# A change to a kernel

A Trainium2 kernel in raw Bass. Each change is traced through the code before it is run; then its result is given, and at the end why.

## The inputs

From the reference program:

~~~python
D_MODEL = 1024
BATCH = 1
SEQ = 256
DEPTH = 2
GRID_W = 64
CTX_LEN = 256
Q_BLOCK = 128
EPS = 1e-6
ROPE_BASE = 10000.0
N_MOD = 6
SC_WIDTH = D_MODEL // 2
SC_IN = 3 * SC_WIDTH
SC_KERNEL = 3
MLA_V = 128
MLA_NOPE = 128
MLA_ROPE = 64
MLA_HEADS = (D_MODEL - SC_WIDTH) // MLA_V
MLA_Q_RANK = 3 * D_MODEL // 8
MLA_KV_RANK = D_MODEL // 4
EVEN_IN = SC_IN + MLA_Q_RANK + MLA_KV_RANK + MLA_ROPE
MLA_SCALE = (MLA_NOPE + MLA_ROPE) ** -0.5
DIFF_WIDTH = 3 * D_MODEL // 4
DIFF_HEAD = 64
DIFF_HEADS = DIFF_WIDTH // (2 * DIFF_HEAD)
DIFF_SCALE = DIFF_HEAD ** -0.5
FNET_WIDTH = D_MODEL - DIFF_WIDTH
FNET_GROUPS = 4
FNET_GROUP_DIM = FNET_WIDTH // FNET_GROUPS
ODD_IN = 3 * DIFF_WIDTH + FNET_WIDTH
D_FF = ((8 * D_MODEL // 3 + 127) // 128) * 128
N_EXPERTS = 8
TOP_K = 2
kernel_name = 'hybrid_diffusion_conv_mla_diffattn_fnet_moe'
_drawn_inputs = setup_inputs
def setup_inputs(seed: int = 0) -> dict:
    key = jax.random.key(seed)
    ks = iter(list(jax.random.split(key, 32)))
    ne, no = (DEPTH + 1) // 2, DEPTH // 2
    D, F, E = D_MODEL, D_FF, N_EXPERTS
    def nrm(shape, std):
        return std * jax.random.normal(next(ks), shape, jnp.float32)
    def gain(shape):
        return 1.0 + nrm(shape, 0.02)
    return {
        'x': nrm((BATCH, SEQ, D), 1.0),
        'c': nrm((BATCH, D), 1.0),
        'ctx': nrm((BATCH, CTX_LEN, D), 1.0),
        'c_ctx': nrm((D,), 1.0),
        'ev_mod_w': nrm((ne, D, N_MOD * D), 0.5 * D ** -0.5),
        'ev_mod_b': nrm((ne, N_MOD * D), 0.02),
        'ev_norm_g': gain((ne, 4, D)),
        'ev_w_in': nrm((ne, D, EVEN_IN), D ** -0.5),
        'ev_conv_w': nrm((ne, SC_KERNEL, SC_WIDTH), SC_KERNEL ** -0.5),
        'ev_q_norm_g': gain((ne, MLA_Q_RANK)),
        'ev_w_uq': nrm((ne, MLA_Q_RANK, MLA_HEADS * (MLA_NOPE + MLA_ROPE)), MLA_Q_RANK ** -0.5),
        'ev_kv_norm_g': gain((ne, MLA_KV_RANK)),
        'ev_w_ukv': nrm((ne, MLA_KV_RANK, MLA_HEADS * (MLA_NOPE + MLA_V)), MLA_KV_RANK ** -0.5),
        'ev_w_out': nrm((ne, D, D), D ** -0.5),
        'ev_ffn_gate': nrm((ne, D, F), D ** -0.5),
        'ev_ffn_up': nrm((ne, D, F), D ** -0.5),
        'ev_ffn_down': nrm((ne, F, D), F ** -0.5),
        'od_mod_w': nrm((no, D, N_MOD * D), 0.5 * D ** -0.5),
        'od_mod_b': nrm((no, N_MOD * D), 0.02),
        'od_norm_g': gain((no, 4, D)),
        'od_w_in': nrm((no, D, ODD_IN), D ** -0.5),
        'od_lambda': nrm((no, 4, DIFF_HEAD), 0.1),
        'od_subln_g': gain((no, 2 * DIFF_HEAD)),
        'od_w_out': nrm((no, D, D), D ** -0.5),
        'od_router': nrm((no, D, E), D ** -0.5),
        'od_exp_gate': nrm((no, E, D, F), D ** -0.5),
        'od_exp_up': nrm((no, E, D, F), D ** -0.5),
        'od_exp_down': nrm((no, E, F, D), F ** -0.5),
    }
def setup_inputs(seed=0):
    import zlib
    import numpy as np
    out = dict(_drawn_inputs(seed))
    spreads = {}
    factors = {'ev_q_norm_g': 4.879, 'ev_kv_norm_g': 7.227, 'od_subln_g': 4.159}
    for name, (base, spread) in spreads.items():
        noise = np.random.default_rng([zlib.crc32(name.encode()), seed]).standard_normal(out[name].shape)
        drawn = base * np.exp(spread * noise) if base else spread * noise
        out[name] = __import__('jax').numpy.asarray(drawn.astype(out[name].dtype))
    for name, factor in factors.items():
        out[name] = (out[name] * factor).astype(out[name].dtype)
    return out
~~~

## The kernel

This version passes the check below. Parts that the changes do not touch are left out, as marked.

~~~python
import math
from contextlib import ExitStack
import concourse.bass as bass
import numpy as np
from concourse import mybir
ALU = mybir.AluOpType
ACT = mybir.ActivationFunctionType
AX = mybir.AxisListType
F32 = mybir.dt.float32
F32R = mybir.dt.float32r
I32 = mybir.dt.int32
P = 128
D = 1024
KD = D // P
TL = 256
T = 512
# ... lines 17 to 21 left out
QR, KVR = 3, 2
# ... lines 23 to 27 left out
PIECE = 2048
N_MOD = 48
MOD_FIRST, MOD_WIN = 8, 18
WIN = 9
# ... lines 32 to 35 left out
JOINT = 4
M_WOUT, M_GU, M_DOWN, M_OIN, M_OOUT, MAIN = 9, 13, 35, 46, 56, 60
MOE_STREAM = 2 + NE * PER_EXPERT + AHEAD
EARLY_SLOTS = 3
OIN_COLUMNS = (0, 1, 2, 9, 3, 4, 5, 6, 7, 8)
SLOTS = 11
SPLITS = 3
def s_win(p):
    return MOD_FIRST + 3 * p
def s_mod(n):
    if n < MOD_FIRST:
        return n
    m = n - MOD_FIRST
    return MOD_FIRST + 3 * (m // 2) + 1 + m % 2 if m < MOD_WIN else MOD_FIRST + WIN + MOD_WIN + m - MOD_WIN
def s_main(i):
    if M_OIN <= i < M_OOUT:
        i = M_OIN + OIN_COLUMNS[i - M_OIN]
    return s_win(i) if i < WIN else S_WOUT + i - WIN
NORM_MODS, ATT_MODS, OUT_MODS, GAP_MODS = 12, 31, 35, 40
# ... lines 55 to 61 stand in the diff
            + mods(GAP_MODS + 6, N_MOD) + main(M_OIN + 4, MAIN))
# ... lines 63 to 68 stand in the diff
               ("qn", QR), ("kvn", KVR), ("subln", 1), ("lam", 4), ("router", 64)):
    VEC[_n] = (_at, _w)
    _at += _w
NVEC = _at
N_E1, N_Q, N_KV, N_EYL, N_EYC, N_E2L, N_E2C, N_EFL, N_EFC, N_O1L, N_O1C, N_OY, N_O2 = range(13)
LATENT, CONTEXT, ALL = (0, TL), (TL, T), (0, T)
NORM_DIM = {N_Q: QR * P, N_KV: KVR * P}
NORM_COLS = {N_EYL: LATENT, N_E2L: LATENT, N_EYC: CONTEXT, N_E2C: CONTEXT, N_EFL: LATENT, N_EFC: CONTEXT, N_O1L: LATENT,
             N_O1C: CONTEXT, N_OY: LATENT, N_O2: LATENT}
NORM_BANK = {N_EYC: 5, N_E2C: 5, N_EFC: 5, N_O1C: 5}
def each(n, count=KD):
    return [(n, k) for k in range(count)]
# ... lines 81 to 83 left out
SQ_ORDER = (each(N_E1) + each(N_Q, QR) + each(N_KV, KVR) + [(EY[h], p) for p, h in OUT_UNITS[:6]] + each(N_E2L)[:6]
            + [(N_EYC, 2)] + each(N_E2L)[6:] + [(N_EYC, 3)] + each(N_E2C) + each(N_EFL) + each(N_EFC)
            + each(N_O1L) + each(N_O1C) + each(N_OY) + each(N_O2))
T_ORDER = (each(N_E1) + each(N_Q, QR) + each(N_KV, KVR) + each(N_EYL)
           + [e for k in range(KD) for e in ((N_E2L, k), (N_EYC, k))] + each(N_E2C)
           + each(N_EFL) + each(N_EFC)[:2] + each(N_O1L) + each(N_EFC)[2:] + each(N_O1C) + each(N_OY))
ROOTS = [N_E1, N_Q, N_KV, N_EYL, N_E2L, N_EYC, N_E2C, N_EFL, N_EFC, N_O1L, N_O1C, N_OY, N_O2]
SQ_AT, T_AT, ROOT_AT = ({e: i for i, e in enumerate(order)} for order in (SQ_ORDER, T_ORDER, ROOTS))
# ... lines 92 to 104 left out
def rinv_free(n):
    lo, hi = NORM_COLS.get(n, ALL)
    older = [p for p in ROOTS[:ROOT_AT[n]] if NORM_COLS.get(p, ALL)[0] < hi and lo < NORM_COLS.get(p, ALL)[1]]
    return max([0] + [i + 1 for e, i in T_AT.items() if e[0] in older])
def sums_free(n):
    older = [ROOT_AT[p] + 1 for p in ROOTS[:ROOT_AT[n]] if bank_of(p) == bank_of(n)]
    return max([0] + older)
EVACS = ([("w", p) for p in range(WIN)] + [("o", u) for u in range(8)] + [("gu", u) for u in range(6)]
         + [("g", m) for m in range(3, NF)] + [("i", p) for p in range(10)] + [("t", p) for p in range(4)])
EVAC_AT = {e: i for i, e in enumerate(EVACS)}
def evac_by(e):
    kind, i = e
    return "dve" if kind in ("g", "gu") or kind == "w" and 2 <= i < 6 else "act"
def evac_banks(e):
    kind, i = e
    if kind in ("o", "gu"):
# ... lines 121 to 128 left out
    for kind, first, count in (("w", 0, WIN), ("g", M_GU, NF), ("i", M_OIN, 10), ("t", M_OOUT, 4)):
# ... lines 130 to 132 left out
    order = []
# ... lines 134 to 148 left out
def build(nc, x_d, vec_d, cst_d, rope_d, dft_d, uq_d, ukv_d, w_d, out_d):
    sent = nc.dram_tensor("sent", (NE * SLOTS_OF, D), F32).ap()
    back = nc.dram_tensor("back", (NE * SLOTS_OF, D), F32).ap()
    with ExitStack() as ctx:
# ... lines 153 to 155 left out
        def sem(name):
            if name not in sems:
                sems[name] = ctx.enter_context(nc.semaphore(name))
            return sems[name]
        ps = ctx.enter_context(nc.psum_tensor("ps", [P, 8, 512], F32))
        raw = sb("raw", [P, SLOTS * PIECE + 2 * (JOINT - 1)])
        wh = sb("wh", [P, SPLITS, PIECE], F32R)
        wl = sb("wl", [P, SPLITS, PIECE], F32R)
        ah = sb("ah", [P, KD, T], F32R)
        al = sb("al", [P, KD, T], F32R)
# ... lines 166 to 168 left out
        cst = sb("cst", [P, 5, P])
# ... lines 170 to 172 left out
        mod0 = sb("mod0", [P, 48, 2])
        mod1 = sb("mod1", [P, 48, 2])
        scl = sb("scl", [P, 2, 4, KD, 2])
# ... lines 176 to 210 left out
        xn = area(8192, KD, T)
# ... lines 212 to 238 left out
        xeh, xel = (a[:, 4:6, :].rearrange("p a b -> p (a b)").rearrange("p (k s) -> p k s", k=KD) for a in (ah, al))
# ... lines 240 to 244 left out
        def vc(name, a=0, b=None):
            o, w = VEC[name]
            return vec[:, o + a:o + (w if b is None else b)]
        router = vc("router").rearrange("p (k e) -> p k e", k=KD)
        lower = vc("mod_b0", 0, 64).rearrange("p (a b) -> p a b", a=NE)
        router_shift, shift_logits = vc("mod_b0", 64, 72), vc("mod_b0", 72, 80)
        diag = sq[:, :, :].rearrange("p a (b c) -> p (a b) c", c=P)
        def eight(at):
            return small[:, at:at + 16].rearrange("p (t e) -> p t e", t=2)
        L, ex, picked, rank = eight(16), eight(32), eight(48), eight(64)
# ... lines 255 to 261 stand in the diff
        sq_ready, ssq_done, root_ready, rinv_ready, t_ready = map(
            sem, ("sq_ready", "ssq_done", "root_ready", "rinv_ready", "t_ready"))
        consts_set = sem("consts_set")
        mod_h, mod_hi, mod_lo, res_done = map(sem, ("mod_h", "mod_hi", "mod_lo", "res_done"))
        mod_used = sem("mod_used")
        cond_ready, modv_ready, scales_ready = map(sem, ("cond_ready", "modv_ready", "scales_ready"))
        SENT = 4
        class Pass:
            def __init__(self, no):
                self.no = no
                self.J = PIECES * no
                self.used = MAIN + PIECES * no
# ... lines 274 to 284 stand in the diff
        def slot(n):
            return raw[:, n * PIECE:(n + 1) * PIECE]
        block = ctx.enter_context(nc.Block())
# ... lines 288 to 298 stand in the diff
                    heads = uq_d.rearrange("p k (h c) -> p k h c", h=HEADS)
                    for k in range(QR):
                        sp.dma_start(uq[:, k, 0:512].rearrange("p (h c) -> p h c", h=HEADS), heads[:, k, :, 0:P]
                                     ).then_inc(sem("uq_loaded"), 16)
                        sp.dma_start(uq[:, k, 512:768].rearrange("p (h c) -> p h c", h=HEADS), heads[:, k, :, P:192]
                                     ).then_inc(sem("uq_loaded"), 16)
                    sp.dma_start(ukv, ukv_d).then_inc(sem("ukv_loaded"), 16)
                if (kind, i) == ("main", M_OIN + 5):
# ... lines 307 to 320 stand in the diff
                    sp.wait_ge(w_lo, MAIN - EARLY_SLOTS + j + 1)
                if j == EARLY_SLOTS + 1:
                    sp.wait_ge(sem("o_lo"), DH)
                if j == EARLY_SLOTS:
                    sp.wait_ge(res_done, RES_BEFORE[N_O2])
                if j == SLOTS - 1:
                    sp.wait_ge(sem("tok_f32"), len(tok_parts))
                if j == SLOTS - 2:
                    sp.wait_ge(sem("first_ps"), 2)
                    sp.wait_ge(sem("rows_moved"), 16 * SENT)
                sp.dma_start(slot(j), w_d[S_MOE + j]).then_inc(landed[j], 16)
            def load(J, turns, first):
                with sp.Fori(0, turns) as e:
                    for r in range(PER_EXPERT):
                        sp.wait_ge(w_lo, PER_EXPERT * e + (MAIN + J + r - SLOTS + 1))
                        sp.dma_start(slot((J + r) % SLOTS),
                                     w_d[bass.ds(PER_EXPERT * e + (S_MOE + first + r), 1)].rearrange("o p n -> (o p) n")
                                     ).then_inc(landed[(J + r) % SLOTS], 16)
                for i in range(first + PER_EXPERT * turns, PIECES):
                    J_i = J - first + i
                    sp.wait_ge(w_lo, MAIN + J_i - SLOTS + 1)
                    at = i if i < PIECES - 1 else i + 2
                    sp.dma_start(slot(J_i % SLOTS), w_d[S_MOE + at]).then_inc(landed[J_i % SLOTS], 16)
            load(SLOTS, NE - 1, SLOTS)
            sp.wait_ge(sem("count_ready"), 1)
            most = sp.value_load(cnt[0:1, 0:1], min_val=0, max_val=TL)
            with sp.If(most > P):
                sp.wait_ge(sem("out_ready"), 16)
                load(PIECES, NE - 1, 0)
                sp.wait_ge(sem("out_ready"), 32)
            for n in range(4):
                t, at = n // 2, 4 * (n % 2)
                sp.wait_ge(sem("out_ready"), 4 * n + 4)
                sp.dma_start(out_d[:, at:at + 4, t * P:(t + 1) * P], out_x[:, at:at + 4, t * P:(t + 1) * P]).then_inc(sem("stored"), 16)
            sp.wait_ge(sem("stored"), 16 * 4)
        @block.scalar
        def _(act):
            chain = [0]
            def link(ins):
                chain[0] += 1
                ins.then_inc(sem("act_chain"), 1)
                act.wait_ge(sem("act_chain"), chain[0])
            done = [0]
            def split(upto):
                while done[0] <= min(upto, MAIN - 1):
                    s = done[0]
                    act.wait_ge(*ring_landed("main", s))
                    if s == WIN - 1:
                        act.wait_ge(sem("key_doubled"), 1)
                    if s >= SPLITS:
                        act.wait_ge(w_used, s - SPLITS + 1)
                    for h in range(2):
                        act.activation(wh[:, s % SPLITS, half(h)], slot(ring_slot("main", s))[:, half(h)], ACT.Copy
                                       ).then_inc(w_hi, 1)
                    done[0] += 1
            squared = [0]
            def square(n, k, src):
# ... lines 378 to 382 left out
                W = int(np.prod(src.shape[1:]))
                act.activation(sq[:, j % 2, 0:W], src, ACT.Square).then_inc(sq_ready, 1)
# ... lines 385 to 390 left out
            def root(n):
                cols = cols_of(n)
                assert ROOT_AT[n] == rooted[0]
                rooted[0] += 1
                act.wait_ge(ssq_done, last_sq(n))
                if rinv_free(n):
                    act.wait_ge(t_ready, rinv_free(n))
                act.activation(rinv[:, cols], ps[:, bank_of(n), 0:cols.stop - cols.start], ACT.Ln, bias=eps[:, 0:1],
                               scale=1.0 / NORM_DIM.get(n, D)).then_inc(root_ready, 1)
                act.wait_ge(root_ready, ROOT_AT[n] + 1)
                act.activation(rinv[:, cols], rinv[:, cols], ACT.Exp, scale=-0.5).then_inc(rinv_ready, 1)
            def modulate(n, layer, which, shift, k, b):
                modv = (mod0, mod1)[layer]
                act.wait_ge(t_ready, T_AT[n, k] + 1)
                hs = halves_of(n)
                for i, c in enumerate(hs):
                    act.activation(b[:, i * TL:(i + 1) * TL], b[:, i * TL:(i + 1) * TL], ACT.Identity,
                                   bias=modv[:, shift + k, c:c + 1], scale=scl[:, layer, which, k, c:c + 1]).then_inc(mod_h, 1)
                act.wait_ge(mod_h, MOD_H_BEFORE[n] + len(hs) * (k + 1))
                act.activation(ah[:, k, cols_of(n)], b[:, 0:len(hs) * TL], ACT.Copy).then_inc(mod_hi, 1)
            act.wait_ge(vecs_loaded, 16)
            act.wait_ge(sem("cond_cleared"), 1)
            act.activation(condP[:, 2 * (JOINT - 1):].rearrange("p (k m) -> p k m", k=KD)[:, :, 0:2], vc("cond").rearrange("p (k c) -> p k c", k=KD), ACT.Silu).then_inc(cond_ready, 1)
            act.preload_act_table_set(LN_EXP)
            def rows(q):
                act.wait_ge(mod_used, JOINT * q + JOINT)
                if q >= 2:
                    act.wait_ge(sem("mod_cols"), q - 1)
# ... lines 419 to 435 stand in the diff
                if evac_by(("w", p)) == "dve":
                    continue
                act.wait_ge(w_used, p + 1)
                bank = 2 * (p % 2)
                dst = {0: (b_gate[:, 0, :], b_gate[:, 1, :]), 1: (b_gate[:, 2, :], b_gate[:, 3, :]),
                       6: (zq[:, 0, :], zq[:, 1, :]), 7: (zq[:, 2, :], zkv[:, 0, :]),
                       8: (zkv[:, 1, :], k_pe)}[p]
# ... lines 443 to 445 left out
            squares(N_Q, lambda k: zq[:, k, :], chunks=range(QR))
            squares(N_KV, lambda k: zkv[:, k, :], chunks=range(KVR))
            root(N_Q)
            for c in range(HEADS):
                act.wait_ge(sem("conv_ready"), c + 1)
                act.activation(ah[:, c, :], b_gate[:, c, :], ACT.Copy).then_inc(sem("conv_hi"), 1)
            root(N_KV)
            rows(2)
# ... lines 454 to 495 left out
            def out_unit(u):
                p, h = OUT_UNITS[u]
                if h:
                    act.wait_ge(w_used, M_WOUT + p + 1)
# ... lines 500 to 507 left out
            def gu_half(u):
                m, h = GU_UNITS[u]
                if h:
                    act.wait_ge(w_used, M_GU + m + 1)
# ... lines 512 to 553 left out
            def hidden_hi(f):
                if f >= 2:
                    if f % 2 == 0:
                        act.wait_ge(sem("f_used"), f // 2)
                    else:
                        act.wait_ge(w_used, M_DOWN + (f - 1) // 2)
                act.wait_ge(evac_dve, evacs(hidden_evac(f), "dve"))
                act.activation(sh[:, f % 2, :], hid[:, f, :], ACT.Copy).then_inc(sem("hid_hi"), 1)
            for m in range(3, NF):
# ... lines 563 to 567 left out
                act.wait_ge(w_used, s + 1)
# ... lines 569 to 576 left out
            act.wait_ge(w_used, M_DOWN + NF // 2)
# ... lines 578 to 588 left out
            def project(p):
                act.wait_ge(w_used, M_OIN + p + 1)
# ... lines 591 to 679 left out
            for h in range(DH):
# ... lines 681 to 683 left out
                act.activation(ah[:, h, 0:TL], o_o[:, h, :], ACT.Copy).then_inc(sem("o_hi"), 1)
            def first_split(j):
                act.wait_ge(landed[j], 16 * (early_landings[j] + 1))
                act.wait_ge(w_used, MAIN - SPLITS + j + 1)
                for h in range(2):
                    act.activation(wh[:, j, half(h)], slot(j)[:, half(h)], ACT.Copy).then_inc(w_hi, 1)
            for p in range(4):
# ... lines 691 to 696 left out
                act.wait_ge(w_used, s + 1)
# ... lines 698 to 703 left out
            for k in range(KD):
                squares(N_O2, lambda k: x[:, k, 0:TL], lambda k: act.wait_ge(res_done, 4 * KD + k + 1), chunks=(k,))
                act.activation(scaled_x[:, k, :], x[:, k, 0:TL], ACT.Copy, scale=scl[:, 1, 2, k, 0:1]).then_inc(sem("x_scaled"), 1)
# ... lines 707 to 719 left out
            def gathered(count):
                act.wait_ge(sem("xe_ps"), count)
                act.activation(xeh[:, :, :].rearrange("p a b -> p (a b)"),
                               ps[:, 6:8, :].rearrange("p a b -> p (a b)"), ACT.Copy).then_inc(sem("xe_h"), 1)
            def experts(no):
                at = Pass(no)
                def split_next(e, j):
                    J = at.J + j
                    act.wait_ge(landed[J % SLOTS], 3 * 16 * e + 16 * (early_landings[J % SLOTS] + J // SLOTS + 1))
                    act.wait_ge(w_used, PER_EXPERT * e + at.used + max(j - SPLITS + 1, 0))
                    for h in range(2):
                        act.activation(wh[:, J % SPLITS, piece_half(h)], slot(J % SLOTS)[:, piece_half(h)], ACT.Copy).then_inc(w_hi, 1)
                def silu(g, used):
                    act.wait_ge(w_used, used)
# ... lines 734 to 739 left out
                def result(e, pieces, banks):
                    if banks == 2:
                        act.wait_ge(w_used, PER_EXPERT * e + at.used + 2 + pieces)
# ... lines 743 to 759 left out
                if no:
                    act.wait_ge(w_lo, MAIN + at.J)
# ... lines 762 to 799 left out
        def _(dve):
            chain = [0]
            def link(ins):
                chain[0] += 1
                ins.then_inc(sem("dve_chain"), 1)
                dve.wait_ge(sem("dve_chain"), chain[0])
            done = [0]
            def split(upto):
                while done[0] <= min(upto, MAIN - 1):
                    s = done[0]
                    for h in range(2):
                        dve.wait_ge(w_hi, 2 * s + h + 1)
                        ins = dve.tensor_tensor(wl[:, s % SPLITS, half(h)], slot(ring_slot("main", s))[:, half(h)],
                                                wh[:, s % SPLITS, half(h)].bitcast(F32), ALU.subtract)
                    ins.then_inc(w_lo, 1)
                    done[0] += 1
            def inverse(n):
                dve.wait_ge(rinv_ready, ROOT_AT[n] + 1)
# ... lines 818 to 822 left out
            def normed(n, src, dst, k):
                counted(n, k, dve.tensor_tensor(dst, src, rinv[:, cols_of(n)], ALU.mult))
            def normed_stream(n, k):
                b = tmp[k % 2][:, 0:len(halves_of(n)) * TL]
                if MOD_BEFORE[n] + k >= 2:
                    dve.wait_ge(mod_lo, MOD_BEFORE[n] + max(k - 1, 0))
                normed(n, x[:, k, cols_of(n)], b, k)
            def low(n, k):
                dve.wait_ge(mod_hi, MOD_BEFORE[n] + k + 1)
                dve.tensor_tensor(al[:, k, cols_of(n)], tmp[k % 2][:, 0:len(halves_of(n)) * TL],
                                  ah[:, k, cols_of(n)].bitcast(F32), ALU.subtract).then_inc(mod_lo, 1)
# ... lines 834 to 843 left out
            def residual_add(n, layer, which, k, b):
                dve.wait_ge(t_ready, T_AT[n, k] + 1)
                for i, c in enumerate(halves_of(n)):
                    dve.scalar_tensor_tensor(
                        out=x[:, k, c * TL:(c + 1) * TL], in0=b[:, i * TL:(i + 1) * TL],
                        scalar=scl[:, layer, which, k, c:c + 1], in1=x[:, k, c * TL:(c + 1) * TL],
                        op0=ALU.mult, op1=ALU.add).then_inc(res_done, 1)
            def residual(n, src, layer, which):
                inverse(n)
                W = len(halves_of(n))
# ... lines 854 to 860 left out
            def flat(v):
                return v.rearrange("p a b -> p (a b)")
            def take_modulation(layer, lo, hi):
                split_quads = lambda v: v.rearrange("p (i a m) -> p i a m", a=2, m=4 * JOINT)
                modv = split_quads((mod0, mod1)[layer][:, 2 * lo:2 * hi, :].rearrange("p n s -> p (n s)"))
                bias = split_quads(vc(f"mod_b{layer}", 4 * lo, 4 * hi))
                c0 = 256 + 48 * layer + 2 * lo
                for a in range(2):
                    part = ps[:, 6 + a, c0:c0 + 2 * (hi - lo)].rearrange("p (i m) -> p i m", m=4 * JOINT)
                    link(dve.tensor_tensor(modv[:, :, a, :], part, bias[:, :, a, :], ALU.add))
            def scale_pre(layer, which, chunk):
                modv = (mod0, mod1)[layer]
                return dve.scalar_tensor_tensor(out=flat(scl[:, layer, which, :, :]), in0=flat(modv[:, chunk:chunk + KD, :]),
                                                scalar=1.0, in1=vc(f"norm{layer}", 16 * which, 16 * which + 16),
                                                op0=ALU.add, op1=ALU.mult)
            def scale_post(layer, which, chunk):
                modv = (mod0, mod1)[layer]
                return dve.tensor_tensor(flat(scl[:, layer, which, :, :]), flat(modv[:, chunk:chunk + KD, :]),
                                         vc(f"norm{layer}", 16 * which, 16 * which + 16), ALU.mult)
            dve.memset(condP, 0.0).then_inc(sem("cond_cleared"), 1)
            dve.memset(eps[:, :], EPS).then_inc(consts_set, 1)
            link(dve.memset(flat(area(4096, HEADS * 2, 258)), 0.0))
            dve.wait_ge(vecs_loaded, 16)
            lam = vc("lam").rearrange("p (a b) -> p a b", b=2)
            dve.tensor_tensor(small[0:64, 0:2], lam[0:64, :, 0], lam[0:64, :, 1], ALU.mult).then_inc(sem("lam_prod"), 1)
            dve.wait_ge(sem("cst_loaded"), 16)
            link(dve.tensor_tensor(pick_rows, ident[:, 0:2 * JOINT], ident[:, 32:32 + 2 * JOINT], ALU.add))
            link(dve.tensor_tensor(pick_rows, pick_rows, ident[:, 64:64 + 2 * JOINT], ALU.add))
            dve.tensor_tensor(pick_rows, pick_rows, ident[:, 96:96 + 2 * JOINT], ALU.add).then_inc(sem("pick_ready"), 1)
            dve.wait_ge(sem("lam_exp"), 1)
# ... lines 891 to 907 stand in the diff
                if c == 0:
                    dve.wait_ge(evac_dve, evacs(("w", 8), "dve"))
                    dve.wait_ge(evac_act, evacs(("w", 1), "act"))
                if c >= 2:
                    dve.wait_ge(sem("conv_ready"), c - 1)
                link(dve.tensor_scalar(t, cu[:, c, :, 1:257], w(1), None, ALU.mult))
                for j in (0, 2):
                    link(dve.scalar_tensor_tensor(out=t, in0=cu[:, c, :, j:j + 256], scalar=w(j), in1=t,
                                                  op0=ALU.mult, op1=ALU.add))
                dve.tensor_tensor(b_gate[:, c, :], tmp[c % 2], b_gate[:, c, :], ALU.mult).then_inc(sem("conv_ready"), 1)
            for p in range(WIN + 1):
                if p == WIN:
                    conv(3)
                    break
                split(min(p + 2, WIN - 1))
# ... lines 923 to 926 left out
                dve.wait_ge(w_used, p + 1)
                if p >= 4:
                    dve.wait_ge(evac_dve, p - 3)
                else:
                    dve.wait_ge(mod_lo, KD)
# ... lines 932 to 934 left out
                dve.tensor_tensor(cu[:, p - 2, :, 1:257], ps[:, bank + 1, :].rearrange("p (s t) -> p s t", s=2),
                                  tmp[p % 2].rearrange("p (s t) -> p s t", s=2), ALU.mult).then_inc(evac_dve, 1)
# ... lines 937 to 941 left out
            def conv_lo(c):
                dve.wait_ge(sem("conv_hi"), c + 1)
                dve.tensor_tensor(al[:, c, :], b_gate[:, c, :], ah[:, c, :].bitcast(F32), ALU.subtract).then_inc(sem("conv_lo"), 1)
            dve.wait_ge(w_used, WIN)
# ... lines 946 to 952 left out
            def rotate(dst, turned, w, signal, buf, heads):
# ... lines 954 to 958 left out
                dve.tensor_tensor(dst, dst, t, ALU.add).then_inc(signal, 1)
# ... lines 960 to 966 left out
            def attention(name, units, scale, scaled, out, begun=None):
# ... lines 968 to 970 left out
                for i in range(len(units) + 3):
                    if i < len(units):
# ... lines 973 to 975 left out
                        if nm == 1:
                            src = ps[:, i % 2, 0:n]
                        else:
                            src = ps[:, 2 * ((i + 1) % 2):2 * ((i + 1) % 2) + 2, :]
                        if name == "diff":
                            dve.tensor_reduce(small[:, cols], src, AX.X, ALU.min).then_inc(s_("negmax"), 1)
                        else:
                            link(dve.tensor_reduce(small[:, cols], src, AX.X, ALU.max))
                            dve.tensor_scalar(small[:, cols], small[:, cols], -scale, None, ALU.mult).then_inc(s_("negmax"), 1)
# ... lines 985 to 1005 left out
            dve.wait_ge(sem("mod_cols"), ATT_MODS // JOINT)
            dve.wait_ge(mod_used, ATT_MODS)
# ... lines 1008 to 1010 left out
            scale_post(0, 3, 40).then_inc(scales_ready, 1)
# ... lines 1012 to 1043 left out
            dve.wait_ge(sem("mod_cols"), GAP_MODS // JOINT)
# ... lines 1045 to 1051 left out
            dve.tensor_reduce(router_shift, weighed.rearrange("p k e -> p e k"), AX.X, ALU.add).then_inc(sem("router_shift"), 1)
# ... lines 1053 to 1056 left out
            for m in range(3, NF):
# ... lines 1058 to 1063 left out
                dve.tensor_tensor(hid[:, m, :], tmp[m % 2], ps[:, 2 * (m % 2) + 1, :], ALU.mult).then_inc(evac_dve, 1)
# ... lines 1065 to 1069 left out
            dve.wait_ge(w_used, M_DOWN + NF // 2)
# ... lines 1071 to 1076 left out
            def sub_residual(n, chunks):
                cols = cols_of(n)
                for k in list(chunks) + [None]:
# ... lines 1080 to 1083 left out
                    before = (k if k is not None else chunks[-1] + 1) - 1
# ... lines 1085 to 1101 left out
            dve.wait_ge(sem("mod_cols"), N_MOD // JOINT)
# ... lines 1103 to 1105 left out
            for p in range(OIN_F, OIN):
# ... lines 1107 to 1110 left out
                if p == 7:
                    dve.tensor_tensor(diag, ident[:, None, :].broadcast_to([P, KD, P]),
                                      mod1[:, 24:24 + KD, 0:1].broadcast_to([P, KD, P]), ALU.mult).then_inc(sem("diag_ready"), 1)
# ... lines 1114 to 1118 left out
            def four_low():
                dve.wait_ge(sem("four_hi"), 1)
                dve.tensor_tensor(al[:, 6:8, 0:TL], ps[:, 6, :].rearrange("p (a b) -> p a b", a=2),
                                  ah[:, 6:8, 0:TL].bitcast(F32), ALU.subtract).then_inc(sem("four_lo"), 1)
# ... lines 1123 to 1129 left out
            for h in range(DH + 1):
                if h % 2 == 0 and h < DH:
                    dve.wait_ge(sem("oroot"), h // 2 + 1)
                if h < DH:
                    dve.scalar_tensor_tensor(out=o_o[:, h, :], in0=o_o[:, h, :], scalar=small[:, 8:9],
                                             in1=o_rinv[:, h, :], op0=ALU.mult, op1=ALU.mult).then_inc(sem("o_ready"), 1)
# ... lines 1136 to 1231 left out
            def gathered(count):
                dve.wait_ge(sem("xe_h"), count)
                dve.tensor_tensor(flat(xel[:, :, :]), ps[:, 6:8, :].rearrange("p a b -> p (a b)"), flat(xeh[:, :, :]).bitcast(F32),
                                  ALU.subtract).then_inc(sem("xe_l"), 1)
            def experts(no):
                at = Pass(no)
                def split_next(e, j):
                    J = at.J + j
                    for h in range(2):
                        dve.wait_ge(w_hi, 2 * PER_EXPERT * e + (2 * (MAIN + J) + h + 1))
                        ins = dve.tensor_tensor(wl[:, J % SPLITS, piece_half(h)], slot(J % SLOTS)[:, piece_half(h)],
                                                wh[:, J % SPLITS, piece_half(h)].bitcast(F32), ALU.subtract)
                    ins.then_inc(w_lo, 1)
                def hidden(g, count):
                    dve.wait_ge(sem("moe_silu"), count)
                    gu = ps[:, g % 2, :].rearrange("p (b w c) -> p b w c", b=2, w=2)
                    dve.tensor_tensor(hh(g).rearrange("p (b c) -> p b c", b=2), silu_t(g).rearrange("p (b c) -> p b c", b=2),
                                      gu[:, :, 1, :], ALU.mult).then_inc(sem("moe_hid"), 1)
# ... lines 1250 to 1282 left out
                dve.wait_ge(w_used, at.used + PIECES)
# ... lines 1284 to 1316 left out
        def _(pool):
            pool.wait_ge(*ring_landed("main", WIN - 1))
# ... lines 1319 to 1326 left out
            rows = lambda c: bass.IndirectOffsetOnAxis(ap=rows_of[:, c:c + 1], axis=0)
# ... lines 1328 to 1330 left out
            for c in range(SENT):
                pool.indirect_dma_start(sent[:, :], rows(c), tok[:, c % 2, :], None).then_inc(sem("rows_moved"), 16)
# ... lines 1333 to 1359 left out
            pool.wait_ge(w_lo, MAIN + PIECES - SLOTS + 2)
# ... lines 1361 to 1372 left out
        def _(pe):
            def mm3(out, lh, ll, rh, rl, start, stop):
                pe.matmul(out, lh, rh, start=start, stop=False)
                pe.matmul(out, lh, rl, start=False, stop=False)
                return pe.matmul(out, ll, rh, start=False, stop=stop)
            summed = [0]
            def sum_square(n, k, parts=1, first=None, last=None):
# ... lines 1380 to 1382 left out
                count = {N_Q: QR, N_KV: KVR, N_EYL: 4, N_EYC: 4}.get(n, KD)
                cols = cols_of(n)
                W = cols.stop - cols.start
# ... lines 1386 to 1392 left out
            def sum_squares(n, chunks=range(KD)):
                for k in chunks:
                    sum_square(n, k)
# ... lines 1396 to 1401 left out
            def mod_piece(n):
                q, j = divmod(n, JOINT)
                pe.wait_ge(*ring_landed("mod", n))
                if j == 0 and q >= 2:
                    pe.wait_ge(sem("mod_rows"), q - 1)
                w = slot(ring_slot("mod", n))
                for k in range(KD):
                    at = 32 * (k % 4)
                    mm = pe.matmul(ps[at:at + 32, 6 + q % 2, 0:256], cond_columns(k, j), w[:, k * 256:(k + 1) * 256],
                                   start=(j == 0 and k < 4), stop=(j == JOINT - 1 and k >= 4))
                mm.then_inc(mod_used, 1)
            def mod_cols(q):
                pe.wait_ge(sem("mod_rows"), q + 1)
                at = 256 + 48 * (JOINT * q // MOD_LAYER0) + 4 * JOINT * (q % (MOD_LAYER0 // JOINT) // 2)
                out = ps[:, 6 + q % 2, at:at + 4 * JOINT].rearrange("p (j c s) -> p j c s", c=2, s=2)
                for c in range(2):
                    mm = pe.matmul(out[:, :, c, :], mod_row(q)[:, c * P:(c + 1) * P], pick_rows, start=True, stop=True)
                mm.then_inc(sem("mod_cols"), 1)
            def claim(e):
                older = [max([v for v in EVACS[:EVAC_AT[e]] if b in evac_banks(v)], key=EVAC_AT.get, default=None)
                         for b in evac_banks(e)]
                for who, taken in (("act", evac_act), ("dve", evac_dve)):
                    counts = [evacs(v, who) for v in older if v and evac_by(v) == who]
                    if counts:
                        pe.wait_ge(taken, max(counts))
            def half_piece(s, bank, h, ready=None, between={}):
# ... lines 1428 to 1430 left out
                for n, (c, k) in enumerate(order):
# ... lines 1432 to 1439 left out
                    if n == 2 * KD - 1:
                        mm.then_inc(w_used if h else sem("half_used"), 1)
            def piece(s, W, first=None, widths=(P, P), tokens=False, half_way=None):
                pe.wait_ge(w_lo, s + 1)
                claim(main_evac(s))
                bank = evac_banks(main_evac(s))[0]
                b = s % SPLITS
                if tokens:
                    for t in range(4):
                        if t == 2 and half_way:
                            half_way()
                        for k in range(KD):
                            mm = mm3(ps[:, bank + t // 2, (t % 2) * 256:(t % 2) * 256 + 256],
                                     ah[:, k, t * P:(t + 1) * P], al[:, k, t * P:(t + 1) * P],
                                     wh[:, b, k * 256:(k + 1) * 256], wl[:, b, k * 256:(k + 1) * 256],
                                     k == 0, k == KD - 1)
                else:
                    order = [(c, k) for k in range(KD) for c in range(2)] if first else [(c, k) for c in range(2) for k in range(KD)]
                    for c, k in order:
                        if first and c == 0:
                            first(k)
                        at = k * 256 + c * P
# ... lines 1462 to 1486 stand in the diff
            sum_squares(N_KV, range(KVR))
            for n in range(MOD_FIRST + 2, NORM_MODS):
                mod_piece(n)
            jobs = []
            for h in range(HEADS):
                jobs.append([(uq[:, k, h * P:(h + 1) * P], zq[:, k, :]) for k in range(QR)])
# ... lines 1493 to 1562 left out
            def scores_e(i):
# ... lines 1564 to 1566 left out
                for u in (i, i + 1):
                    h, j, n, k0 = units[u]
                    r = slice(64 * (h % 2), 64 * (h % 2) + 64)
# ... lines 1570 to 1579 left out
                      5: {(0, 4): unit_sum(4)},
                      6: {(0, 2): unit_sum(5), (0, 4): stream_sum(0), (0, 7): stream_sum(1), (1, 2): stream_sum(2),
                          (1, 5): stream_sum(3)},
                      7: {(0, 1): stream_sum(4), (0, 4): stream_sum(5), (0, 7): unit_sum(6), (1, 2): stream_sum(6),
                          (1, 5): stream_sum(7)}}
            for u, (p, h) in enumerate(OUT_UNITS):
                pe.wait_ge(w_lo, M_WOUT + p + 1)
# ... lines 1587 to 1593 stand in the diff
            mod_piece(OUT_MODS)
            mod_piece(OUT_MODS + 1)
            unit_sum(7)()
            filler(OUT_MODS + 2)
            def context_sum(k):
                sum_square(N_E2C, k - 1)
                if k in (1, 3):
                    filler(OUT_MODS + 3 + k // 2)
                if k == 6:
                    mod_cols(9)
            for u, (m, h) in enumerate(GU_UNITS):
                pe.wait_ge(w_lo, M_GU + m + 1)
                claim(("gu", u))
                half_piece(M_GU + m, (8 + u) % 4, h,
                           (lambda k: pe.wait_ge(mod_lo, MOD_BEFORE[(N_E2L, N_E2C)[h]] + k + 1)) if m == 0 else None,
# ... lines 1609 to 1615 left out
            for f in range(NF):
                s = M_DOWN + f // 2
                if f % 2 == 0:
                    pe.wait_ge(w_lo, s + 1)
# ... lines 1620 to 1626 left out
                mm.then_inc(w_used if f % 2 else sem("f_used"), 1)
# ... lines 1628 to 1637 left out
            def turn(t):
                src = q_o[:, 2 * t:2 * t + 2, :] if t < 3 else k_o[:, 2 * t - 6:2 * t - 4, 0:TL]
# ... lines 1640 to 1644 left out
                pe.matmul(ps[:, 4 + (t + 1) % 2, :], rot, src, start=True, stop=True).then_inc(sem("orope_ps"), 1)
            def latent_chunk(k):
                pe.wait_ge(mod_lo, MOD_BEFORE[N_O1L] + k + 1)
# ... lines 1648 to 1652 left out
            def context_chunk(k):
                pe.wait_ge(mod_lo, MOD_BEFORE[N_O1C] + k + 1)
# ... lines 1655 to 1750 left out
            def gather(count):
                pe.wait_ge(sem("came"), 16 * count)
# ... lines 1753 to 1758 left out
            def experts(no):
                at = Pass(no)
                def gate_up(J, g, half, e):
                    b = J % SPLITS
                    pe.wait_ge(w_lo, PER_EXPERT * e + (MAIN + J + 1))
# ... lines 1764 to 1767 left out
                    mm.then_inc(w_used, 1)
                def down(J, g, e, halves=False):
                    b = J % SPLITS
                    pe.wait_ge(w_lo, PER_EXPERT * e + (MAIN + J + 1))
# ... lines 1772 to 1779 left out
                    mm.then_inc(w_used, 1)
                def turn_hidden(g, count):
                    pe.wait_ge(sem("moe_hid"), count)
# ... lines 1783 to 1809 left out
                for half in range(2):
                    if not no:
                        pe.wait_ge(sem("first_xe_h"), half + 1)
                        pe.wait_ge(sem("first_xe_l"), half + 1)
# ... lines 1814 to 1858 left out
def _constants():
    cst = np.zeros((P, 5, P), np.float32)
    r = np.arange(P)
    cst[r, 0, r] = 1.0
# ... lines 1863 to 1887 left out
def kernel(x, c, ctx, c_ctx, ev_mod_w, ev_mod_b, ev_norm_g, ev_w_in, ev_conv_w, ev_q_norm_g, ev_w_uq,
# ... lines 1889 to 1904 left out
    cst, rope, dft = _constants()
# ... lines 1906 to 1910 left out
    order = [w[:, 0:512]]
# ... lines 1912 to 1915 left out
    at = S_WOUT
# ... lines 1917 to 1921 left out
    gate, up, down = A(od_exp_gate)[0], A(od_exp_up)[0], A(od_exp_down)[0]
    pieces = stream[S_MOE:]
    for e in range(NE):
        both = np.stack([gate[e].reshape(D, NF, P), up[e].reshape(D, NF, P)], 2)
        both = both.reshape(2, 4, P, 11, 512).transpose(3, 0, 2, 1, 4).reshape(11, 2, P, PIECE)
        rows = _rows(down[e])
        own = pieces[2 + e * PER_EXPERT:2 + (e + 1) * PER_EXPERT]
        for q, (kind, g, half) in enumerate(ORDER):
# ... lines 1930 to 1946 left out
~~~

## The check

Each version is built for the chip and then run in the instruction-level simulator with its race detector on. The run must end, and the outputs must be finite and agree with the reference within bounds. A version can fail by a data race, a semaphore race, a deadlock, NaN or inf, wrong values, a read of memory that it has not written, or a refusal by the build. The simulator fills memory that was never written with NaN and refuses most reads of bytes that still belong to an earlier tile. The race detector takes semaphore waits and drains, with what follows from them, as order. Queue order serves between TensorE's matmuls and transposes, except in the row-tile case below; on another engine it does not order a compute instruction's write after an earlier compute instruction's read, whatever the distance. It also counts as data races, when nothing orders them, two engines on one PSUM bank and 32-partition quadrant, reads included; two matmuls from different row tiles of one tiling mode into one bank and quadrant; and two Pool instructions in which different Q7 cores both read or both write the same 16 partitions, the cores being counted from each operand's start partition. A wait on an engine's compute instruction covers its earlier compute instructions. Most reads of SBUF or PSUM bytes last written under another tensor's name are refused, padding included.

## Change 1, to the kernel above

~~~diff
--- before.py
+++ after.py
@@ -55,7 +55,7 @@
 def ring_order():
     mods = lambda a, b: [("mod", n) for n in range(a, b)]
     main = lambda a, b: [("main", i) for i in range(a, b)]
-    return (mods(0, MOD_FIRST - 2) + main(0, 1) + mods(MOD_FIRST - 2, MOD_FIRST) + main(1, WIN) + mods(MOD_FIRST, NORM_MODS) + main(M_WOUT, M_WOUT + 3)
+    return (mods(0, JOINT) + main(0, 2) + mods(JOINT, MOD_FIRST) + main(2, WIN) + mods(MOD_FIRST, NORM_MODS) + main(M_WOUT, M_WOUT + 3)
             + mods(NORM_MODS, ATT_MODS) + main(M_WOUT + 3, M_GU) + mods(ATT_MODS, ATT_MODS + 2) + main(M_GU, M_GU + 1)
             + mods(ATT_MODS + 2, OUT_MODS) + main(M_GU + 1, M_GU + 2) + mods(OUT_MODS, GAP_MODS) + main(M_GU + 2, M_OIN + 2)
             + mods(GAP_MODS, GAP_MODS + 5) + main(M_OIN + 2, M_OIN + 3) + mods(GAP_MODS + 5, GAP_MODS + 6) + main(M_OIN + 3, M_OIN + 4)
@@ -63,6 +63,9 @@
 OIN_F, OIN_K, OIN_V, OIN = 3, 4, 7, 10
 RING = ring_order()
 RING_AT = {e: p for p, e in enumerate(RING)}
+FIRST_MODS = (0, 4, 1, 5, 2, 6, 3, 7)
+FIRST_SLOTS = (7, 8, 3, 9, 0, 1, 2, 3, 8, 9)
+RING_SLOT = [FIRST_SLOTS[p] if p < len(FIRST_SLOTS) else (p - len(FIRST_SLOTS) + 2) % EARLY_SLOTS for p in range(len(RING))]
 VEC = {}
 _at = 0
 for _n, _w in (("cond", 16), ("mod_b0", 96), ("mod_b1", 96), ("norm0", 64), ("norm1", 64), ("conv", 12),
@@ -255,7 +258,8 @@
         top, neg_top, ex_sum, tok_rinv, gate_first, gate_last = (small[:, at:at + 2] for at in (10, 12, 14, 80, 82, 84))
         row_max, row_sum, half_eps, out_rinv = (small[:, at:at + 2] for at in (86, 88, 90, 94))
         half_ss = small[:, 16:20]
-        vecs_loaded, x_loaded, even_loaded, odd_loaded = map(sem, ("vecs_loaded", "x_loaded", "even_loaded", "odd_loaded"))
+        vecs_loaded = sem("vecs_loaded")
+        x_loaded = [sem(f"x_loaded{n}") for n in range(2)]
         landed = [sem(f"landed{i}") for i in range(SLOTS)]
         w_hi, w_lo, w_used = map(sem, ("w_hi", "w_lo", "w_used"))
         evac_act, evac_dve = sem("evac_act"), sem("evac_dve")
@@ -274,11 +278,12 @@
                 self.hid = 11 * NE * no
                 self.turned = 11 * NE * no
                 self.done = NE * no
-        early_landings = [len(RING) // EARLY_SLOTS] * EARLY_SLOTS + [0] * (SLOTS - EARLY_SLOTS)
+        early_landings = [RING_SLOT.count(j) for j in range(SLOTS)]
         def ring_slot(kind, i):
-            return RING_AT[kind, i] % EARLY_SLOTS
+            return RING_SLOT[RING_AT[kind, i]]
         def ring_landed(kind, i):
-            return landed[ring_slot(kind, i)], 16 * (RING_AT[kind, i] // EARLY_SLOTS + 1)
+            p = RING_AT[kind, i]
+            return landed[RING_SLOT[p]], 16 * RING_SLOT[:p + 1].count(RING_SLOT[p])
         def half(h):
             return slice(h * (PIECE // 2), (h + 1) * (PIECE // 2))
         piece_half = half
@@ -288,11 +293,10 @@
         @block.sync
         def _(sp):
             sp.dma_start(vec[:, :], vec_d).then_inc(vecs_loaded, 16)
+            sp.dma_start(cst[:, :, :], cst_d).then_inc(sem("cst_loaded"), 16)
+            for n in range(2):
+                sp.dma_start(x[:, 4 * n:4 * n + 4, :], x_d[:, 4 * n:4 * n + 4, :]).then_inc(x_loaded[n], 16)
             for p, (kind, i) in enumerate(RING):
-                if p == 1:
-                    sp.dma_start(cst[:, :, :], cst_d).then_inc(sem("cst_loaded"), 16)
-                if p == EARLY_SLOTS:
-                    sp.dma_start(x[:, :, :], x_d).then_inc(x_loaded, 16)
                 if (kind, i) == ("main", 3):
                     sp.dma_start(rope[:, :, :], rope_d).then_inc(sem("rope_loaded"), 16)
                     sp.wait_ge(mod_lo, KD)
@@ -307,14 +311,15 @@
                     sp.wait_ge(sem("y2_used"), 1)
                     sp.dma_start(dftc, dft_d[:, 0:256]).then_inc(sem("dftc_loaded"), 16)
                     sp.dma_start(dftt, dft_d[:, 256:1280].rearrange("p (a b) -> p a b", a=4)).then_inc(sem("dftt_loaded"), 16)
-                if p >= EARLY_SLOTS:
-                    before, j = RING[p - EARLY_SLOTS]
+                older = [q for q in range(p) if RING_SLOT[q] == RING_SLOT[p]]
+                if older:
+                    before, j = RING[older[-1]]
                     if before == "main":
                         sp.wait_ge(w_lo, j + 1)
                     else:
                         sp.wait_ge(mod_used, j + 1)
-                src = s_main(i) if kind == "main" else s_mod(i)
-                sp.dma_start(slot(p % EARLY_SLOTS), w_d[src]).then_inc(landed[p % EARLY_SLOTS], 16)
+                src = s_main(i) if kind == "main" else s_mod(FIRST_MODS[i] if i < MOD_FIRST else i)
+                sp.dma_start(slot(RING_SLOT[p]), w_d[src]).then_inc(landed[RING_SLOT[p]], 16)
             still_used = (EARLY_SLOTS, SLOTS - 1, SLOTS - 2)
             for j in [j for j in range(SLOTS) if j not in still_used] + list(still_used):
                 if j < EARLY_SLOTS:
@@ -419,17 +424,21 @@
                 act.activation(mod_row(q), ps[:, 6 + q % 2, 0:256], ACT.Copy).then_inc(sem("mod_rows"), 1)
             act.wait_ge(sem("lam_sums"), 1)
             act.activation(small[:, 2:4], ps[:, 5, 0:2], ACT.Exp).then_inc(sem("lam_exp"), 1)
-            act.wait_ge(x_loaded, 16)
             for k in range(KD):
+                if k % 4 == 0:
+                    act.wait_ge(x_loaded[k // 4], 16)
                 square(N_E1, k, x[:, k, :])
-                if k == 5:
-                    rows(0)
             act.wait_ge(consts_set, 1)
+            root(N_E1)
+            rows(0)
             split(0)
-            root(N_E1)
-            rows(1)
             act.wait_ge(scales_ready, 1)
             for k in range(KD):
+                if k == 2:
+                    split(1)
+                if k == 4:
+                    rows(1)
+                    act.wait_ge(scales_ready, 2)
                 modulate(N_E1, 0, 0, 0, k, xn[:, k, :])
             for p in range(WIN):
                 split(min(p + 2, WIN - 1))
@@ -891,17 +900,33 @@
             link(dve.tensor_tensor(small[:, 6:7], small[:, 3:4], small[:, 2:3], ALU.subtract))
             link(dve.tensor_scalar(small[:, 7:8], small[:, 6:7], -LAM_INIT, None, ALU.add))
             link(dve.tensor_scalar(small[:, 8:9], vc("subln"), 1.0 - LAM_INIT, None, ALU.mult))
-            split(0)
-            inverse(N_E1)
-            for k in range(KD):
-                if k == 5:
-                    dve.wait_ge(sem("mod_cols"), MOD_FIRST // JOINT)
-                    take_modulation(0, 0, MOD_FIRST)
-                    scale_pre(0, 0, 8).then_inc(scales_ready, 1)
-                normed(N_E1, x[:, k, :], xn[:, k, :], k)
-            for k in range(KD):
+            def first_modulation(q):
+                four = lambda v: v.rearrange("p (a q b m) -> p q b a m", a=2, q=2, m=4)[:, q]
+                dve.wait_ge(sem("mod_cols"), q + 1)
+                link(dve.tensor_tensor(four(flat(mod0[:, 0:16, :])), ps[:, 6 + q, 256:272].rearrange("p (b a m) -> p b a m", b=2, m=4),
+                                       four(vc("mod_b0", 0, 32)), ALU.add))
+                chunks = slice(4 * q, 4 * q + 4)
+                dve.scalar_tensor_tensor(out=flat(scl[:, 0, 0, chunks, :]), in0=flat(mod0[:, 8 + 4 * q:12 + 4 * q, :]), scalar=1.0,
+                                         in1=vc("norm0", 8 * q, 8 * q + 8), op0=ALU.add, op1=ALU.mult).then_inc(scales_ready, 1)
+            def first_low(k):
                 dve.wait_ge(mod_hi, k + 1)
                 dve.tensor_tensor(al[:, k, :], xn[:, k, :], ah[:, k, :].bitcast(F32), ALU.subtract).then_inc(mod_lo, 1)
+            inverse(N_E1)
+            dve.wait_ge(mod_used, 2)
+            for k in range(4):
+                normed(N_E1, x[:, k, :], xn[:, k, :], k)
+            first_modulation(0)
+            split(0)
+            for k in range(4):
+                first_low(k)
+                if k == 1:
+                    split(1)
+            dve.wait_ge(mod_used, 7)
+            for k in range(4, KD):
+                normed(N_E1, x[:, k, :], xn[:, k, :], k)
+            first_modulation(1)
+            for k in range(4, KD):
+                first_low(k)
             def conv(c):
                 t = tmp[c % 2].rearrange("p (s t) -> p s t", s=2)
                 w = lambda j: vc("conv", 4 * j + c, 4 * j + c + 1)
@@ -1462,25 +1487,38 @@
                         mm = mm3(ps[:, bank + c, 0:W], wh[:, b, at:at + P], wl[:, b, at:at + P],
                                  ah[:, k, 0:W], al[:, k, 0:W], k == 0, k == KD - 1)
                 mm.then_inc(w_used, 1)
-            pe.wait_ge(cond_ready, 1)
-            mod_piece(0)
-            mod_piece(1)
             pe.wait_ge(sem("cst_loaded"), 16)
             pe.wait_ge(sem("lam_prod"), 1)
             pe.matmul(ps[:, 5, 0:2], ones[0:64, :], small[0:64, 0:2], start=True, stop=True).then_inc(sem("lam_sums"), 1)
+            sum_squares(N_E1)
+            pe.wait_ge(cond_ready, 1)
             pe.wait_ge(sem("pick_ready"), 1)
             def filler(n):
                 mod_piece(n)
                 if n % JOINT == 1 and n > JOINT:
                     mod_cols(n // JOINT - 1)
-            filler(2)
-            for n in range(3, MOD_FIRST):
-                if n < 7:
-                    sum_squares(N_E1, (2 * n - 6, 2 * n - 5))
-                filler(n)
-            mod_cols(1)
-            for p in range(WIN):
-                piece(p, T, (lambda k: pe.wait_ge(mod_lo, k + 1)) if p == 0 else None)
+            for n in range(JOINT):
+                mod_piece(n)
+            mod_cols(0)
+            for p in range(2):
+                claim(("w", p))
+            for half in range(2):
+                for p in range(2):
+                    pe.wait_ge(w_lo, p + 1)
+                    for k in range(4 * half, 4 * half + 4):
+                        pe.wait_ge(mod_lo, k + 1)
+                        for c in range(2):
+                            at = k * 256 + c * P
+                            mm = mm3(ps[:, 2 * p + c, :], wh[:, p, at:at + P], wl[:, p, at:at + P], ah[:, k, :], al[:, k, :],
+                                     k == 0, k == KD - 1)
+                        if half == 0 and k % 2:
+                            mod_piece(JOINT + 2 * p + k // 2)
+                    if half:
+                        mm.then_inc(w_used, 1)
+                if half == 0:
+                    mod_cols(1)
+            for p in range(2, WIN):
+                piece(p, T)
             sum_squares(N_Q, range(QR))
             mod_piece(MOD_FIRST)
             mod_piece(MOD_FIRST + 1)
@@ -1587,7 +1625,7 @@
                 claim(("o", u))
                 half_piece(M_WOUT + p, u % 4, h, between=beside.get(u, {}))
                 if u == 2:
-                    pe.wait_ge(scales_ready, 2)
+                    pe.wait_ge(scales_ready, 3)
                     mod_piece(ATT_MODS)
                 if 3 <= u <= 5:
                     filler(ATT_MODS + u - 2)
~~~

### Trace

1. Hunks in order.
- `ring_order`: mods 0–3, main 0–1, mods 4–7, main 2–8 at the head of the ring.
- New `FIRST_MODS`, `FIRST_SLOTS`, `RING_SLOT` set source order and raw slot.
- `x_loaded` becomes two semaphores; `even_loaded` and `odd_loaded` go.
- `early_landings`, `ring_slot`, `ring_landed` count from `RING_SLOT`.
- SP: `cst` and `x` are loaded before the ring; the reuse wait looks up the last older entry of the same slot.
- ACT: root before `rows(0)`, `split(1)` at k=2, `rows(1)` at k=4.
- DVE: `first_modulation(q)`, `first_low(k)`, waits on `mod_used` 2 and 7.
- PE: squares first, main 0 and 1 interleaved over two halves in banks 0–3, mods 4–7 between them; `scales_ready` 3 at u=2.

2. Head of the ring. Positions 0–9 take slots 7, 8, 3, 9, 0, 1, 2, 3, 8, 9, which are mods 0–3, main 0, main 1, mods 4–7. From position 10, `(p - 10 + 2) % 3` gives 2, 0, 1: main 2, 3, 4. Position 7 waits `mod_used` 3 (mod 2), position 8 waits 2, position 9 waits 4, position 10 waits 5, position 11 `w_lo` 1, position 12 `w_lo` 2. Each reader of the older content is covered.

3. Can the head deadlock? At main 3 SP waits `mod_lo` 8. By then mods 0–7 and main 0–2 are issued. PE needs `mod_lo` 1–4 and `w_lo` 1–2 for half 0. ACT gives modulate 0, 1, then `split(1)`, then 2, 3; DVE gives low 0, 1, `split(1)`, low 2, 3. PE then emits mods 4, 5 (p=0) and 6, 7 (p=1), so `mod_used` reaches 8. `rows(1)` and DVE's `mod_used` 7 follow, then `mod_cols(1)` and `scales_ready` 2. The chain moves; no cycle shows.

4. Does the permuted modulation land in the right chunks? `FIRST_MODS` gives q=0 the sources 0, 4, 1, 5: shift chunks 0, 1, scale 8, 9, shift 2, 3, scale 10, 11. The PSUM view `(b a m)` reads j=2b+a, and the destination `(a q b m)` places it at 16a+8q+4b+m. Scale for a=1, q=0 lands at chunks 8–11, which `mod0[:, 8 + 4 * q:12 + 4 * q, :]` reads; the gain is `norm0` 8q to 8q+8. Both operands are legal for VectorE: one PSUM input and one SBUF input. Values agree.

5. Banks 6 and 7. `mod_cols(0)` waits `mod_rows` 1. Mods 4–7 write bank 7, after DVE's `first_modulation(0)` has read bank 6. Mod 8, into bank 6, comes after PE has waited for `mod_lo` 8, which follows the DVE read of bank 6. The Trainium skill's PSUM page asks for guarding by bank and quadrant, and that holds here. The base of `area` is left out, so whether slots 3, 7, 8 and 9 alias `xn` or `b_gate` cannot be settled from its definition; the waits 2 and 7 fit `xn` lying in slots 7 and 8 (mods 0, 1 and 6), and ACT's evacuation waits `w_used` 1, which follows all mods 4–7 on PE.

6. Split inputs and squares: x is waited at k=0 and k=4, so both halves are covered before ACT squares them; DVE's reads follow `rinv_ready`, which follows ACT. `split` for main 0 and 1 uses `wh` buffers 0 and 1 and the new PE loop reads buffer p, the same ones.

7. Tail of the ring: does the last trip still agree with fixed constants? Mods total 48 and main totals 60, so `len(RING)` is 108. Before, 108 was a multiple of 3 and positions 105, 106, 107 (main 57, 58, 59) used slots 0, 1, 2. Now position 105 gives 97 % 3 = 1, position 106 gives 98 % 3 = 2, position 107 gives 99 % 3 = 0. So main 57 is in slot 1, main 58 in slot 2, main 59 in slot 0.

8. The code after the ring still assumes the old placement. It runs j = 0, 1, 2, 4, … with `if j < EARLY_SLOTS:` and `sp.wait_ge(w_lo, MAIN - EARLY_SLOTS + j + 1)`, then `sp.dma_start(slot(j), w_d[S_MOE + j])`. For j=1 the wait is `w_lo` 59, and main 57 needs 58: safe. For j=2 the wait is 60, and main 58 needs 59: safe. For j=0 the wait is 58, but main 59 in slot 0 needs 60.

9. Can another wait close it? On SP, position 107 waited only `w_lo` 57 (its older entry at position 104 is main 56). Next comes `w_lo` 58, which shows the split of main 57 and nothing about main 59. SP never waits on `landed[0]`. The two DMAs both write slot 0, and the Trainium skill's DMA page says DMAs through the same queue are not ordered; only the completion semaphore is. ACT's split of main 59 waits `w_used` 57 and reads slot 0, and DVE's subtract reads it later still, both unordered with the expert DMA. Nothing printed closes the overlap.

10. Side effect: both DMAs also add 16 to `landed[0]`, so ACT's wait for main 59 can be met by a mixture of increments. The per-slot totals in `early_landings` are themselves right: `first_split(0)` expects one more landing than the ring gives. This is a second symptom of the same overlap, while the overlapping write exists from the issue of the DMA. If the detector were off, main 59 would be split from expert weights.

11. Weighing: the head traces clean as far as it is printed. The tail has an overlap independent of data: expert piece 0 goes to slot 0 after `w_lo` 58 while main 59 still lies there unread. It holds on every schedule, since no edge exists. The forecast is a data race on raw slot 0, with the race on `landed[0]` as the nearest alternative.

Verdict before the run: it fails with a data race (chance of passing: 4 in 100).

### Result

The version failed with a data race.

~~~text
RaceCondition: Single-core race (core 0)
WRITE(raw) without proper synchronization with prior op WRITE(raw) that updates landed0 to 544, but this WRITE only waited on landed0 >= 528. Both are SDMA packets (numbered per (queue, engine) ring, over the whole run, in the order their producers registered them): prior is packets on HWDGE queue of SP (qSPDynamicHW) engines 0,1,2,3,4,5,6,7,8,9,10,11,12,13,14,15 (#121 on engine 0); current is packets on HWDGE queue of SP (qSPDynamicHW) engines 0,1,2,3,4,5,6,7,8,9,10,11,12,13,14,15 (#122 on engine 0): same ring (engine 0), but no packet from #121 up to (not including) #122 carries DMB or WB, a [cut]
Prior Instruction I-276 :  SP DMACopy wait:S[w_lo]>=57 out=[dt.float32@raw_set:[[22534, 128], [1, 2048]]] in=[dt.float32@in_w_set+28049408:[[2048, 128], [1, 2048]]] queue=qSPDynamicHW mode=Copy oob_is_err=True cce_op=AluOpType.bypass single_packet=False ant_dge_precooked=True  update:S[landed0]+=16
Current Instruction I-278 :  SP DMACopy wait:S[w_lo]>=58 out=[dt.float32@raw_set:[[22534, 128], [1, 2048]]] in=[dt.float32@in_w_set+28311552:[[2048, 128], [1, 2048]]] queue=qSPDynamicHW mode=Copy oob_is_err=True cce_op=AluOpType.bypass single_packet=False ant_dge_precooked=True  update:S[landed0]+=16
~~~

## Trying a fix

Steps 7 to 9 found it: I-276 (`w_lo` 57) loads main 59, taking `landed0` to 544; I-278 (`w_lo` 58) loads the expert piece. The cut message agrees. Rotating slots 0–2 throughout `FIRST_SLOTS` and `RING_SLOT` puts main 57–59 where the old waits expect them.

~~~diff
--- before.py
+++ after.py
@@ -65,6 +65,6 @@
 RING_AT = {e: p for p, e in enumerate(RING)}
 FIRST_MODS = (0, 4, 1, 5, 2, 6, 3, 7)
-FIRST_SLOTS = (7, 8, 3, 9, 0, 1, 2, 3, 8, 9)
-RING_SLOT = [FIRST_SLOTS[p] if p < len(FIRST_SLOTS) else (p - len(FIRST_SLOTS) + 2) % EARLY_SLOTS for p in range(len(RING))]
+FIRST_SLOTS = (7, 8, 3, 9, 2, 0, 1, 3, 8, 9)
+RING_SLOT = [FIRST_SLOTS[p] if p < len(FIRST_SLOTS) else (p - len(FIRST_SLOTS) + 1) % EARLY_SLOTS for p in range(len(RING))]
 VEC = {}
 _at = 0
~~~

Positions 105, 106 and 107 now take slots 0, 1 and 2, so the waits 58, 59 and 60 cover main 57, 58 and 59. Positions 10 to 12 still replace mod 4, main 0 and main 1, so the head keeps its order. The landing totals become 33, 34 and 34 for slots 0 to 2, and `early_landings` counts them. The main risk is a later fault that the race hid, likely in a left-out part or in the reused slots 3, 7, 8 and 9. Chance of passing: 87 in 100.

The patched version passed the check.

The run confirms that the rotated placement fits the printed waits after the ring; the patched version was not run on a chip. The patch cures the fault: positions 105 to 107 again end in slots 0, 1 and 2. It adds no wait and gives up no part of the change. The fit still rests on the constant 1 and on 108 entries; the SP wait after the ring, derived from `RING_SLOT`, is the other place to mend.

## Why change 1 failed

A raw slot may be reloaded only after the last read of its last occupant, which for a main piece is DVE's part of its split, and DMAs on one queue are not ordered among their writes; the Trainium skill's DMA page gives only the completion semaphore as order. Before the change, `p % EARLY_SLOTS` over 108 entries made the fixed waits fit. A chip is exposed too: main 59 can be overwritten before it is split, and two DMAs share one landing semaphore (not run).

The trace in hindsight. Steps 7 to 9 decided it: 97, 98 and 99 modulo 3 against the fixed waits, and "main 59 in slot 0 needs 60" against 58. These steps hold on recounting.

Step 5 rested on the left-out base of `area`. The patched version passes with slots 3, 7, 8 and 9 used as before and only slots 0 to 2 rotated, so that doubt is settled for the simulator, as are the deadlock question of step 3 and the permutation of step 4.

The last sentence of step 10 goes too far: main 59 could be split wholly or partly from expert weights, depending on when the two DMAs land, but the code does not make that certain. The second symptom in step 10, mixed increments on `landed[0]`, is gone as well. Slot 0 now ends with main 57, whose split follows ACT's wait for its landing, and the expert load follows that split through `w_lo` 58.

To carry over. When a change alters how ring positions map to buffers, recompute which entry last occupies each buffer and check every hand-written reuse wait after the ring against it, not only the waits inside the loop.
